# A change to a kernel

A Trainium2 kernel in raw Bass. Each change is traced through the code before it is run; then its result is given, and at the end why.

## The inputs

From the reference program:

~~~python
D_MODEL = 1024
BATCH = 1
SEQ = 256
DEPTH = 1
DEC_BATCH = 8
DEC_SEQ = 4
PAST_LEN = 2048
PAGE_SIZE = 128
POOL_WINDOWS = (2, 4, 8, 16)
POOL_GROUPS = 4
POOL_GROUP_DIM = D_MODEL // 8
D_POOL = POOL_GROUPS * POOL_GROUP_DIM
POOL_BUF = 16 - 1
RET_HEADS = 4
RET_DK = D_MODEL // 8
RET_DV = D_MODEL // 4
D_RET_K = RET_HEADS * RET_DK
D_RET_V = RET_HEADS * RET_DV
RET_CHUNK = 128
ROPE_BASE = 10000.0
IN_WIDTHS = (D_POOL, D_RET_K, D_RET_K, D_RET_V, D_RET_V, D_MODEL, D_MODEL)
D_IN = D_POOL + 2 * D_RET_K + 2 * D_RET_V + 2 * D_MODEL
N_EXPERTS = 64
TOP_K = 8
N_GROUPS = 8
TOPK_GROUPS = 4
D_EXPERT = D_MODEL // 4
ROUTED_SCALE = 2.5
N_MOD = 6
EPS = 1e-6
kernel_name = "hybrid_pool_retention_moe_decode_step"
_drawn_inputs = setup_inputs
def setup_inputs(seed: int = 0) -> dict:
    key = jax.random.key(seed)
    ks = jax.random.split(key, 32)
    nrm = jax.random.normal
    f32 = jnp.float32
    inp = {
        "x_prompt": nrm(ks[0], (BATCH, SEQ, D_MODEL), f32),
        "x_sample": nrm(ks[1], (DEC_BATCH, DEC_SEQ, D_MODEL), f32),
        "c_prompt": nrm(ks[2], (BATCH, D_MODEL), f32),
        "c_sample": nrm(ks[3], (DEC_BATCH, D_MODEL), f32),
        "state_pool": nrm(ks[4], (DEPTH, DEC_BATCH, POOL_BUF, D_POOL), f32),
        "state_ret": 0.5 * nrm(ks[5], (DEPTH, DEC_BATCH, RET_HEADS, RET_DK, RET_DV), f32),
        "w_ada": 0.5 * D_MODEL ** -0.5 * nrm(ks[6], (DEPTH, D_MODEL, N_MOD * D_MODEL), f32),
        "b_ada": 0.01 * nrm(ks[7], (DEPTH, N_MOD * D_MODEL), f32),
        "g_norm1": 1.0 + 0.01 * nrm(ks[8], (DEPTH, D_MODEL), f32),
        "w_in": D_MODEL ** -0.5 * nrm(ks[9], (DEPTH, D_MODEL, D_IN), f32),
        "w_pool_group": POOL_GROUP_DIM ** -0.5 * nrm(ks[10], (DEPTH, POOL_GROUPS, POOL_GROUP_DIM, POOL_GROUP_DIM), f32),
        "pool_scale": 1.0 + 0.1 * nrm(ks[11], (DEPTH, D_POOL), f32),
        "w_branch_pool": D_POOL ** -0.5 * nrm(ks[12], (DEPTH, D_POOL, D_MODEL), f32),
        "w_branch_ret": D_RET_V ** -0.5 * nrm(ks[13], (DEPTH, D_RET_V, D_MODEL), f32),
        "w_out": D_MODEL ** -0.5 * nrm(ks[14], (DEPTH, D_MODEL, D_MODEL), f32),
        "g_norm2": 1.0 + 0.01 * nrm(ks[15], (DEPTH, D_MODEL), f32),
        "w_router": D_MODEL ** -0.5 * nrm(ks[16], (DEPTH, D_MODEL, N_EXPERTS), f32),
        "b_router": 0.01 * nrm(ks[17], (DEPTH, N_EXPERTS), f32),
        "w_exp_gate": D_MODEL ** -0.5 * nrm(ks[18], (DEPTH, N_EXPERTS, D_MODEL, D_EXPERT), f32),
        "w_exp_up": D_MODEL ** -0.5 * nrm(ks[19], (DEPTH, N_EXPERTS, D_MODEL, D_EXPERT), f32),
        "w_exp_down": D_EXPERT ** -0.5 * nrm(ks[20], (DEPTH, N_EXPERTS, D_EXPERT, D_MODEL), f32),
        "w_sh_gate": D_MODEL ** -0.5 * nrm(ks[21], (DEPTH, D_MODEL, D_EXPERT), f32),
        "w_sh_up": D_MODEL ** -0.5 * nrm(ks[22], (DEPTH, D_MODEL, D_EXPERT), f32),
        "w_sh_down": D_EXPERT ** -0.5 * nrm(ks[23], (DEPTH, D_EXPERT, D_MODEL), f32),
        "g_final": 1.0 + 0.01 * nrm(ks[24], (D_MODEL,), f32),
    }
    return inp
def setup_inputs(seed=0):
    import zlib
    import numpy as np
    out = dict(_drawn_inputs(seed))
    spreads = {}
    factors = {}
    for name, (base, spread) in spreads.items():
        noise = np.random.default_rng([zlib.crc32(name.encode()), seed]).standard_normal(out[name].shape)
        drawn = base * np.exp(spread * noise) if base else spread * noise
        out[name] = __import__('jax').numpy.asarray(drawn.astype(out[name].dtype))
    for name, factor in factors.items():
        out[name] = (out[name] * factor).astype(out[name].dtype)
    return out
~~~

## The kernel

This version passes the check below. Parts that the changes do not touch are left out, as marked.

~~~python
from contextlib import ExitStack
import numpy as np
import concourse.bass as bass
from concourse import mybir
ALU = mybir.AluOpType
ACT = mybir.ActivationFunctionType
F32 = mybir.dt.float32
F32R = mybir.dt.float32r
I32 = mybir.dt.int32
AX_X = mybir.AxisListType.X
P = 128
D = 1024
KD = D // P
SEQ, DEC_B, DEC_L = 256, 8, 4
NS = DEC_B * DEC_L
T = SEQ + NS
TOK = [(0, P), (P, P), (SEQ, NS)]
# ... lines 18 to 20 left out
G = 4
DV = 256
CHUNK = 128
NMOD = 6
NSEQ = 1 + DEC_B
CQ = 32
AC = 4 * 512
E = 64
# ... lines 29 to 35 left out
C_ID, C_SWAP, C_ONES = 0, P, 2 * P
# ... lines 37 to 42 left out
C_KDEC = C_ICNT + G * 16
C_KDECS = C_KDEC + G
# ... lines 45 to 69 left out
NCH = E + 40
MIN_Q, MAX_Q = MID // 4, (MID + MAX_OVER) // 4
Z_U, Z_Q, Z_K, Z_G, Z_A, Z_B = 0, 4, 8, 12, 20, 28
NZ = 36
V_ADA, V_G1, V_G2, V_GF, V_PS = 0, 48, 56, 64, 72
NV = 76
# ... lines 76 to 93 left out
def shape_constants():
# ... lines 95 to 105 left out
    ks = P ** -0.5
# ... lines 107 to 133 left out
def bcast(ap, at, n):
    wide = ap.unsqueeze(at)
    shape = list(wide.shape)
    shape[at] = n
    return wide.broadcast_to(shape)
def build(nc, consts, x_prompt, x_sample, c_prompt, c_sample, state_pool, state_ret, w_ada, b_ada, g_norm1,
# ... lines 140 to 145 left out
    with ExitStack() as ctx:
        def sb(name, shape):
            return ctx.enter_context(nc.sbuf_tensor(name, shape, F32))
        def sb_r(name, shape):
            return ctx.enter_context(nc.sbuf_tensor(name, shape, F32R))
        def sem(name):
            return ctx.enter_context(nc.semaphore(name))
        xT = sb("xT", [P, KD, T])
        hT = sb("hT", [P, KD, T])
        cst = sb("cst", [P, NC_COLS])
        modT = sb("modT", [P, NMOD * KD, NSEQ])
        vecT = sb("vecT", [P, NV])
        cT = sb("cT", [P, KD, CQ])
        rstd = sb("rstd", [P, T])
        wpg = sb("wpg", [P, G, P])
        wrt = sb("wrt", [P, KD, E])
        brow = sb("brow", [P, E])
        eps_col = sb("eps_col", [P, 1])
        mixer = ExitStack()
        def mb(name, shape):
            return mixer.enter_context(nc.sbuf_tensor(name, shape, F32))
# ... lines 167 to 173 left out
        S = mb("S", [P, G, DEC_B, DV])
        scratch = mb("scratch", [P, 5100])
        v = mb("v", [P, 3, D])
        zT = mb("zT", [P, NZ, T])
# ... lines 178 to 198 left out
        yh = sb_r("yh", [P, D])
        yl = sb_r("yl", [P, D])
# ... lines 201 to 209 left out
        xs = sb_r("xs", [P, D])
        pt = [sb_r(f"pt{j}", [P, T]) for j in range(2)]
        gslot = [sb(f"gslot{j}", [P, 1]) for j in range(2)]
        keyc = sb("keyc", [P, 3, NCH])
        gatec = sb("gatec", [P, 3, NCH])
# ... lines 215 to 217 left out
        def rb(name, shape):
            return routing.enter_context(nc.sbuf_tensor(name, shape, F32))
        hidS = rb("hidS", [P, 2, T])
        sgS = rb("sgS", [P, 2, T])
        keyT = rb("keyT", [E, T + NS])
        gateT = rb("gateT", [E, T])
        selc = rb("selc", [E, NCH])
        selb = rb("selb", [E, NCH])
# ... lines 226 to 229 left out
        w_gu[4] = sb("w_gu4", [P, 2, KD, DE])
# ... lines 231 to 234 left out
        ident = cst[:, C_ID:C_ID + P]
        swap = cst[:, C_SWAP:C_SWAP + P]
        ones = cst[:, C_ONES:C_ONES + P]
        xin = scratch[:, 0:3 * D].rearrange("p (t d) -> p t d", t=3)
        gs2 = cT[:, :, 0:NSEQ]
# ... lines 240 to 251 left out
        squares = scratch[:, 0:KD * T].rearrange("p (r t) -> p r t", r=KD)
        QW = DEC_B * (NS + DEC_L)
# ... lines 254 to 259 stand in the diff
        free = [sem(f"free{i}") for i in range(8)]
        class Tiles:
            def __init__(self):
                self.n = 0
            def take(self, k=1):
                a = self.n
                self.n += k
                return a if k == 1 else range(a, a + k)
# ... lines 268 to 292 left out
        mready = [sem(f"mready{i}") for i in range(8)]
        mfree = [sem(f"mfree{i}") for i in range(8)]
        class Fills:
# ... lines 296 to 298 left out
            def on(self, b):
                self.count[b] += 1
                return b, self.count[b] - 1
            def take(self, k=1):
                got = [self.on((self.n + j) % 8) for j in range(k)]
                self.n += k
                return got[0] if k == 1 else got
        M = Fills()
        B_ADA, B_MOD = 0, 1
# ... lines 308 to 327 left out
            x_a += ring_of_six(4)
            x_ss += [ring_of_six(4) for h in range(2)]
# ... lines 330 to 353 stand in the diff
        class Turn:
            placed = 0
# ... lines 356 to 392 left out
        M.count = [n + (N_LH - 2) * per[b] for b, n in enumerate(M.count)]
# ... lines 394 to 400 left out
        before = list(M.count)
# ... lines 402 to 407 left out
        M.count = before
# ... lines 409 to 421 left out
        def m_fill_wait(pe, f, q=None):
            if f[1] > 0:
                pe.wait_ge(mfree[f[0]], later(f, q))
        def m_read_wait(eng, f, q=None):
            eng.wait_ge(mready[f[0]], later((f[0], f[1] + 1), q))
        def m_drain_wait(eng, f, q=None):
            eng.wait_ge(mfree[f[0]], later((f[0], f[1] + 1), q))
        ld = {k: sem(f"loaded_{k}") for k in ("consts", "x", "small", "pool", "state", "wpg", "router", "tables")}
        ring_in = [sem(f"ring_in{i}") for i in range(RING)]
# ... lines 431 to 437 stand in the diff
        dve_chain = sem("dve_chain")
# ... lines 439 to 446 left out
        n_wo = [n_mix + 11, n_mix + 12]
# ... lines 448 to 457 left out
        def wblk(n):
            return ring[:, slot(n), :].rearrange("p (k c) -> p k c", k=KD)
# ... lines 460 to 476 left out
        def part(n):
            rat[0] += n
            return rwork[:, rat[0] - n:rat[0]]
        def by_token(n):
            return part(3 * n).rearrange("p (t e) -> p t e", t=3)
        sc_s, sc_b, sc_m, sc_r, gates, sel, keys = (by_token(E) for _ in range(7))
# ... lines 483 to 489 stand in the diff
        oE = ework[:, 22:62]
        e_keys, e_above = ework[:, 64:128], ework[:, 128:192]
        def table(at_, n):
            return ctab[:, at_ - C_TIE:at_ - C_TIE + n]
        N_FRONT_STORES = 1 + 2 + 1 + G
        block = ctx.enter_context(nc.Block())
# ... lines 496 to 499 left out
        def _(sp):
            sp.dma_start(cst[:, 0:C_COS], consts[:, 0:C_COS]).then_inc(ld["consts"], 16)
            sp.dma_start(crow[0:1, :], c_prompt).then_inc(ld["small"], 16)
            sp.dma_start(crow[1:NSEQ, :], c_sample).then_inc(ld["small"], 16)
            sp.dma_start(xin[:, 0:2, :], x_prompt[0].rearrange("(t p) d -> p t d", p=P)).then_inc(ld["x"], 16)
            sp.dma_start(xin[0:NS, 2, :], x_sample.rearrange("b l d -> (b l) d")).then_inc(ld["x"], 16)
            for row, src, n in ((V_ADA, b_ada, 48), (V_G1, g_norm1, 8), (V_G2, g_norm2, 8), (V_PS, pool_scale, 4)):
                sp.dma_start(vrow[row:row + n, :], src[0].rearrange("(r c) -> r c", c=P)).then_inc(ld["small"], 16)
# ... lines 508 to 576 left out
            for h in range(G):
                for n in x_ss[h]:
                    m_drain_wait(sp, n)
                sp.dma_start(new_ret_sample[0, :, h].rearrange("b d e -> d b e"), S[:, h, :, :]).then_inc(stored, 16)
            sp.wait_ge(stored, 16 * N_FRONT_STORES)
            sp.dma_start(ctab[:, :], consts[0:E, C_TIE:NC_ALL]).then_inc(ld["tables"], 16)
# ... lines 583 to 585 left out
            m_read_wait(sp, x_n2)
# ... lines 587 to 592 left out
                return routed(sp.value_load(ids[0:1, bass.ds(entry, 1)], min_val=0, max_val=E - 1))
            def load_down(j, wd):
                sp.dma_start(w_dn[j][:, :, :], wd).then_inc(dn_in[j], 16)
            sp.wait_ge(S_["chunks_s"], 2)
            m_drain_wait(sp, m_gatec)
            wg, wu, wd = expert(F_LH + 4)
            load_gate_up(w_gu[4], wg, wu, gu_in[4])
            load_down(4, wd)
            light = [expert(F_LH + j) for j in range(4)]
            for s in range(2):
# ... lines 603 to 654 left out
        def _(pe):
# ... lines 656 to 771 left out
            def filled(ins, n):
                ins.then_inc(mready[n[0]], 1)
            def mout(n):
                return bank[n[0]]
# ... lines 776 to 795 left out
            def features(fills, w, srcT, kt=KD):
                for f, n in enumerate(fills):
                    m_fill_wait(pe, n)
                    for k in range(kt):
                        last = pe.matmul(mout(n)[:, 0:T], w[:, k, f * P:(f + 1) * P], srcT[:, k, :],
                                         start=(k == 0), stop=(k == kt - 1))
                    filled(last, n)
# ... lines 803 to 875 left out
            def state_update(h):
                for n in x_ss[h]:
                    m_fill_wait(pe, n)
                for j in range(2):
                    for r in range(4):
                        rows = slice(r * NS, (r + 1) * NS)
# ... lines 882 to 886 left out
            for n in x_pg:
                m_drain_wait(pe, n)
            wbp = ring[:, slot(n_bp), :].rearrange("p (k c) -> p k c", k=G)
            pe.wait_ge(S_["kbl"], 1)
            for half in range(2):
                features(x_a[4 * half:4 * half + 4], wbp[:, :, half * BC:(half + 1) * BC], hT, kt=G)
                for h in (2 * half, 2 * half + 1):
# ... lines 894 to 935 stand in the diff
                pe.matmul(mout(m_cnt)[0:E, 0:E], ones[0:w, 0:E], sel[0:w, t, :], start=(t == 0), stop=(t == 2))
            for t, (t0, w) in enumerate(TOK):
                last = pe.matmul(mout(m_cnt)[0:E, E:E + 1], sel[0:w, t, :], ones[0:w, 0:1], start=(t == 0), stop=(t == 2))
            filled(last, m_cnt)
            m_fill_wait(pe, m_rank)
            up = cst[:, C_UP:C_UP + P]
            for t, (t0, w) in enumerate(TOK):
                for b in range(t + 1):
# ... lines 944 to 958 stand in the diff
                    m_fill_wait(pe, n)
# ... lines 960 to 971 stand in the diff
            for k in range(KD):
                m_fill_wait(pe, m_sd[k])
                for f in range(2):
# ... lines 975 to 989 stand in the diff
                    f0 = (2 * c + k) * P
                    o = mout(n)[:, k * width:(k + 1) * width]
# ... lines 992 to 996 left out
            def scatter(fills, ks, buf, q):
                for k in ks:
                    m_fill_wait(pe, fills[k], q)
# ... lines 1000 to 1002 left out
            def expert_turn(turn, n_next, q=None):
                for s, kind in enumerate(turn.kinds):
# ... lines 1005 to 1038 left out
                    m_drain_wait(pe, turn.h[s], q)
                    for j in js:
                        pe.wait_ge(dn_in[j], loads_of(turn, kind, q) * 16)
                    for n in turn.c[s]:
                        m_fill_wait(pe, n, q)
                    for f in range(2):
                        for c in range(2):
                            for u in range(ne):
                                last = pe.matmul(mout(turn.c[s][c])[u * ns:(u + 1) * ns, :], hidT[:, f, u * ns:(u + 1) * ns],
                                                 w_dn[js[u]][:, f, c * BC:(c + 1) * BC], start=(f == 0), stop=(f == 1))
                            if f == 1:
                                filled(last, turn.c[s][c])
# ... lines 1051 to 1057 stand in the diff
            t_fixed.a_before = m_a0
            expert_turn(t_fixed, 2)
# ... lines 1060 to 1065 left out
            for n in t_quad.c_before[0]:
                m_drain_wait(pe, n, turns)
            scatter(m_el, range(KD), (t_quad.u0 + 1) % 2, turns)
            m_fill_wait(pe, m_nf, turns)
            for k in range(KD):
                pe.wait_ge(S_["x2_sq"], k + 1)
                last = pe.matmul(mout(m_nf)[:, 0:T], ones, sq2[:, k, :], start=(k == 0), stop=(k == KD - 1))
            filled(last, m_nf)
            for c in range(2):
                pe.wait_ge(S_["yT"], 4 * (c + 1))
# ... lines 1076 to 1082 left out
        def _(act):
            def copy(dst, src, **kw):
                return act.activation(dst, src, ACT.Copy, **kw)
# ... lines 1086 to 1134 left out
            def msrc(n):
                return bank[n[0]]
            def mfreed(ins, n):
                ins.then_inc(mfree[n[0]], 1)
# ... lines 1139 to 1150 left out
            act.activation(squares[:, :, SEQ:T], turned, ACT.Square).then_inc(S_["osq"], 1)
            mfreed(copy(zT[:, Z_Q:Z_Q + KD, SEQ:T], turned), x_ot)
            for g in range(G):
                m_read_wait(act, x_pg[g])
                mfreed(act.activation(hT[:, g, :], msrc(x_pg[g])[:, 0:T], ACT.Copy,
                                      scale=vecT[:, V_PS + g:V_PS + g + 1]), x_pg[g])
            def ada_row(g):
                m_read_wait(act, x_ada[g])
                mfreed(copy(arow_b, msrc(x_ada[g])[:, :]), x_ada[g])
            def m_root(n, mean_of, dst):
                m_read_wait(act, n)
                mfreed(act.activation(dst, msrc(n)[:, 0:T], ACT.Sqrt, scale=1.0 / mean_of, bias=eps_col[:, 0:1]), n)
# ... lines 1163 to 1174 stand in the diff
            for t, (t0, w) in enumerate(TOK):
                for c in range(2):
                    n = m_hx[2 * t + c]
                    m_read_wait(act, n)
                    dst = grouped(xh[:, t, :] if t < 2 else xs[0:NS, :], c)
                    copy(dst, strided(msrc(n)[0:w, :])).then_inc(S_["yh_s"], 1)
            for k in range(KD):
                m_read_wait(act, m_sd[k])
# ... lines 1183 to 1187 left out
            def expert_turn(turn, n_next, q=None):
                for s in range(len(turn.kinds)):
# ... lines 1190 to 1197 left out
                    for c in range(2):
                        n = turn.c[s][c]
                        m_read_wait(act, n, q)
                        act.activation(yh[:, c * BC:(c + 1) * BC], msrc(n)[:, :], ACT.Copy, scale=gslot[buf][:, 0:1])\
                           .then_inc(S_["yh_s"], 1)
# ... lines 1203 to 1213 left out
            mfreed(act.activation(rstd[:, :], msrc(m_nf)[:, 0:T], ACT.Sqrt, scale=1.0 / D, bias=eps_col[:, 0:1]), m_nf)
            for c in range(2):
                for t, (t0, w) in enumerate(TOK):
# ... lines 1217 to 1222 stand in the diff
            def link(ins):
                chain[0] += 1
                ins.then_inc(dve_chain, 1)
                dve.wait_ge(dve_chain, chain[0])
# ... lines 1227 to 1232 left out
            def normed():
                link(dve.reciprocal(rstd[:, :], rstd[:, :]))
                link(dve.tensor_tensor(hT[:, :, :], xT[:, :, :], bcast(rstd[:, :], 1, KD), ALU.mult))
            def modulation_scale(gs, g_at, scale):
                link(dve.scalar_tensor_tensor(gs[:, :, :], modT[:, scale:scale + KD, :], 1.0,
                                              bcast(vecT[:, g_at:g_at + KD], 2, NSEQ), ALU.add, ALU.mult))
            def modulate(gs, shift, modulated):
                hs = toks(hT[:, :, SEQ:T])
                link(dve.tensor_tensor(hs, hs, bcast(gs[:, :, 1:NSEQ], 3, DEC_L), ALU.mult))
                dve.tensor_tensor(hs, hs, bcast(modT[:, shift:shift + KD, 1:NSEQ], 3, DEC_L), ALU.add)
                for k in range(KD):
                    dve.tensor_scalar(hT[:, k, 0:SEQ], hT[:, k, 0:SEQ], gs[:, k, 0:1], modT[:, shift + k, 0:1],
                                      ALU.mult, ALU.add).then_inc(modulated, 1)
            def mod_rows(rows_at, g):
                by_block = lambda ap: ap.rearrange("p (c f) s -> p c f s", c=4)
                rows = slice(16 * g, 16 * g + 16)
# ... lines 1249 to 1293 left out
            for t, (t0, w) in enumerate(TOK):
                read_wait(dve, 0, z_kt[t])
                w = P if t == 2 else w
                dst, dec = (ktok[:, t, :], C_KDEC) if t < 2 else (ktoks, C_KDECS)
# ... lines 1298 to 1334 left out
            def msrc(n):
                return bank[n[0]]
            def mfreed(ins, n):
                ins.then_inc(mfree[n[0]], 1)
# ... lines 1339 to 1368 left out
            def under_gate(h):
# ... lines 1370 to 1374 left out
                dve.tensor_tensor(gg, gg, zT[:, Z_Q + h:Z_Q + h + G + 1:G, :], ALU.mult).then_inc(S_["gated"], 1)
# ... lines 1376 to 1386 left out
            def turned_rows(g):
                m_read_wait(dve, x_mod[g])
                mfreed(mod_rows(msrc(x_mod[g]), 1 + g), x_mod[g])
            for h in range(G):
# ... lines 1391 to 1396 stand in the diff
                    state_added(h - 1)
                    state_added(h)
            for j in range(KD):
                m_read_wait(dve, x_r[j])
                b = zT[:, Z_B + j, :]
                mfreed(dve.tensor_tensor(b, b, msrc(x_r[j])[:, 0:T], ALU.mult), x_r[j])
                m_drain_wait(dve, x_r[j])
                m_drain_wait(dve, x_a[j])
                dve.tensor_tensor(zT[:, Z_A + j, :], zT[:, Z_A + j, :], b, ALU.add).then_inc(S_["merged"], 1)
# ... lines 1406 to 1436 stand in the diff
                    last = dve.max(gtop[:, t, g, :], sc_b[:, t, g * EG:(g + 1) * EG])
            link(last)
            link(dve.tensor_tensor(gsc[:, :, 0:NG], gtop[:, :, :, 0], gtop[:, :, :, 1], ALU.add))
# ... lines 1440 to 1465 left out
            def shared_rows(f):
                m_drain_wait(dve, m_sgu[f])
                m_read_wait(dve, m_sgu[2 + f])
                mfreed(dve.tensor_tensor(hidS[:, f, :], sgS[:, f, :], msrc(m_sgu[2 + f])[:, 0:T], ALU.mult), m_sgu[2 + f])
            dve.wait_ge(ld["tables"], 16)
# ... lines 1471 to 1475 left out
            m_drain_wait(dve, m_cnt)
            link(dve.tensor_scalar(e_above, e_keys, e_key, None, ALU.is_gt))
            link(dve.tensor_reduce(e_rank, e_above, AX_X, ALU.add))
            link(dve.tensor_scalar(selc[:, 0:E], table(C_RANK, E), e_rank, None, ALU.is_equal))
            link(dve.tensor_tensor(e_keys, selc[:, 0:E], table(C_CAP, E), ALU.mult))
            link(dve.tensor_reduce(e_cap, e_keys, AX_X, ALU.add))
# ... lines 1482 to 1488 stand in the diff
            dve.memset(selb[:, 0:E], 0.0)
            over, later, right = selc[:, E:NCH], selb[:, E:NCH], oE
            dve.wait_ge(S_["no_s"], 1)
            link(dve.tensor_scalar(later, cst[0:E, C_OVER:C_OVER + 40], e_ob, None, ALU.subtract))
            link(dve.tensor_scalar(right, later, e_no, None, ALU.is_lt))
# ... lines 1494 to 1500 stand in the diff
            chain[0] += 1
            dve.wait_ge(dve_chain, chain[0])
            mfreed(dve.tensor_copy(ids[:, :], msrc(m_ids)[0:1, 0:NCH]), m_ids)
            link(dve.tensor_reduce(q_n, q_full, AX_X, ALU.add))
            m_drain_wait(dve, m_ids)
# ... lines 1506 to 1508 left out
            m_read_wait(dve, m_rank)
            link(dve.memset(keys, 0.0))
            for t, (t0, w) in enumerate(TOK):
                last = dve.scalar_tensor_tensor(keys[0:w, t, :], msrc(m_rank)[0:w, t * E:(t + 1) * E], KEY0, sel[0:w, t, :],
# ... lines 1513 to 1518 stand in the diff
                    m_read_wait(dve, n)
                    dve.wait_ge(S_["yh_s"], 2 * t + c + 1)
# ... lines 1521 to 1538 stand in the diff
                if before is not None:
                    dve.wait_ge(S_["ohg_s"], before)
# ... lines 1541 to 1562 left out
            def expert_turn(turn, kinds_next, entry_next, q=None):
                for s, kind in enumerate(turn.kinds):
# ... lines 1565 to 1569 left out
                    dve.wait_ge(S_["sg_s"], at(q, 2, turn.u0 + s + 1))
# ... lines 1571 to 1581 left out
                    for c in range(2):
                        n = turn.c[s][c]
                        dve.wait_ge(S_["yh_s"], at(q, 4, 6 + 2 * (turn.u0 + s) + c + 1))
                        cc = slice(c * BC, (c + 1) * BC)
                        mfreed(dve.scalar_tensor_tensor(yl[:, cc], msrc(n)[:, :], gslot[buf][:, 0:1],
# ... lines 1587 to 1596 stand in the diff
            expert_turn(t_fixed, LH, F_LH)
            with dve.Fori(0, N_LH - 1) as i:
# ... lines 1599 to 1604 left out
            for k in range(KD):
                m_drain_wait(dve, m_el[k], turns)
# ... lines 1607 to 1611 left out
            for k in range(KD):
                dve.tensor_tensor(sq2[:, k, :], xT[:, k, :], xT[:, k, :], ALU.mult).then_inc(S_["x2_sq"], 1)
# ... lines 1614 to 1622 left out
def kernel(**inputs):
# ... lines 1624 to 1627 left out
    args = [nc.dram_tensor("consts", arrays["consts"].shape, F32, kind="ExternalInput").ap()]
    for name in _INS:
        arrays[f"in_{name}"] = np.ascontiguousarray(inputs[name])
        args.append(nc.dram_tensor(f"in_{name}", arrays[f"in_{name}"].shape, F32, kind="ExternalInput").ap())
    for i, shape in enumerate(_OUTS):
        args.append(nc.dram_tensor(f"out_{i}", shape, F32, kind="ExternalOutput").ap())
# ... lines 1634 to 1636 left out
~~~

## The check

Each version is built for the chip and then run in the instruction-level simulator with its race detector on. The run must end, and the outputs must be finite and agree with the reference within bounds. A version can fail by a data race, a semaphore race, a deadlock, NaN or inf, wrong values, a read of memory that it has not written, or a refusal by the build. The simulator fills memory that was never written with NaN and refuses most reads of bytes that still belong to an earlier tile.

## Change 1, to the kernel above

~~~diff
--- before.py
+++ after.py
@@ -254,6 +254,13 @@
         qblk = scratch[:, 2304:2304 + G * QW].rearrange("p (h c) -> p h c", h=G)
         kblk = scratch[:, 3456:3456 + 2 * G * P].rearrange("p (j n) -> p j n", j=2)
         otok = scratch[:, 4480:4480 + DV]
+        seq_hot = (zT[0:NSEQ, 8, 0:SEQ], zT[0:NSEQ, 9, 0:NS])
+        shift_rows = zT[0:NSEQ, 10, 0:E]
+        stack = zT[:, 10, E:2 * E]
+        shift_tok = zT[:, 11, 0:3 * E].rearrange("p (t e) -> p t e", t=3)
+        x_g = zT[:, Z_G:Z_G + KD, :]
+        halves = zT[:, Z_B, :]
+        sq_sum = zT[:, Z_B + 1, :]
         sTs = scratch[0:NS, 4736:4736 + G * NS].rearrange("p (h q) -> p h q", h=G)
         bank = [ctx.enter_context(nc.psum_tensor(f"bank{i}", [P, 512], F32)) for i in range(8)]
         ready = [sem(f"ready{i}") for i in range(8)]
@@ -330,24 +337,25 @@
         x_r = ring_of_six(KD)
         x_m = ring_of_six(KD)
         x_n2 = ring_of_six()
-        x_ada, x_mod = [], []
-        for g in range(2):
-            x_ada.append(M.on(B_ADA))
-            x_mod.append(M.on(B_MOD))
-        m_rt = M.take(3)
+        x_ada, x_mod = [M.on(B_ADA)], [M.on(B_MOD)]
+        x_ls, x_lr = M.on(B_MOD), M.on(B_MOD)
+        x_ada.append(M.on(B_ADA))
+        x_mod.append(M.on(B_MOD))
+        x_l0, x_lt = M.on(B_ADA), M.on(B_MOD)
+        M.n = 3
         m_sgu = M.take(2)
         m_cnt = M.take()
         m_rank = M.take()
-        m_sgu.append(M.take())
         m_ob = M.take()
         m_sgu.append(M.take())
         m_ids = M.take()
-        m_hx = M.take(6)
         m_keyT = M.take()
         m_gateT = M.take()
-        m_sd = M.take(KD)
+        m_sgu.append(M.take())
         m_keyc = M.take()
         m_gatec = M.take()
+        m_hx = M.take(6)
+        m_sd = M.take(KD)
         m_a0 = M.take(4)
         B_GU, B_T, B_C = 0, 1, 2
         B_RING = (3, 4, 5, 6, 7)
@@ -431,7 +439,8 @@
         stored = sem("stored")
         S_ = {}
         for name in ("eps", "ada_used", "xT_sq", "h1", "rot", "qd_s", "pm", "kbl", "osq", "qblk",
-                     "gated", "merged", "x1_sq", "h2", "router_set", "x2_sq", "yT", "gates_s", "yh_s", "sg_s", "xh_s", "y_staged",
+                     "gated", "merged", "x1_p", "xg_p", "xg_s", "x1_sq", "acc_s", "stack", "ls_s", "lr_s", "l0_s", "lt_s", "logit",
+                     "rstd_s", "h2_m", "h2_p", "h2_s", "scored", "cleared", "router_set", "x2_sq", "yT", "gates_s", "yh_s", "sg_s", "xh_s", "y_staged",
                      "tile_hi", "tile_lo", "x_hi", "x_lo",
                      "sel_s", "no_s", "chunks_s", "tables_s", "oh_s", "ohg_s", "zero_s"):
             S_[name] = sem(name)
@@ -483,7 +492,7 @@
         gtop = part(3 * NG * 8).rearrange("p (t g e) -> p t g e", t=3, g=NG)
         gsc, grep = by_token(12), by_token(12)
         gsort, gmask, gfill, etop = (by_token(8) for _ in range(4))
-        wsum, winv = part(3), part(3)
+        wsum, winv, cols_rstd = part(3), part(3), part(3)
         e_no, e_ob, e_key, e_rank, e_cap, e_cnt, e_more = (ework[:, j:j + 1] for j in range(7))
         e_full = ework[:, 8:12]
         q_full, q_n = ework[0:1, 12:21], ework[0:1, 21:22]
@@ -894,42 +903,76 @@
                     state_update(h)
             slab(4)
             slab(5)
+            pe.wait_ge(ld["router"], 32)
+            m_drain_wait(pe, x_mod[0])
+            m_fill_wait(pe, x_ls)
+            for k in range(KD):
+                last = pe.matmul(mout(x_ls)[0:NSEQ, 0:E], modT[:, 3 * KD + k, :], wrt[:, k, :],
+                                 start=(k == 0), stop=(k == KD - 1))
+            filled(last, x_ls)
             pe.wait_ge(S_["gated"], G)
             for j in range(2):
                 arrived(pe, n_br[j])
                 features(x_r[4 * j:4 * j + 4], wblk(n_br[j]), zT[:, Z_G:Z_G + KD, :])
                 if j == 0:
+                    pe.wait_ge(S_["stack"], 3)
+                    m_drain_wait(pe, x_ls)
+                    m_fill_wait(pe, x_lr)
+                    for t, (t0, w) in enumerate(TOK):
+                        hot = seq_hot[0][:, t0:t0 + w] if t < 2 else seq_hot[1]
+                        last = pe.matmul(mout(x_lr)[0:w, t * E:(t + 1) * E], hot, shift_rows, start=True, stop=True)
+                    filled(last, x_lr)
                     slab(6)
                     slab(7)
             turn_rows(1)
             pe.wait_ge(S_["merged"], KD)
+            def router_pair(k):
+                if k == 0:
+                    m_fill_wait(pe, x_l0)
+                pe.wait_ge(S_["xg_p"], k + 2)
+                pe.wait_ge(S_["xg_s"], k + 2)
+                for r in range(2):
+                    last = pe.matmul(mout(x_l0)[r * E:(r + 1) * E, 0:T], wrt[:, k + r, :], x_g[:, k + r, :],
+                                     start=(k == 0), stop=(k == KD - 2))
+                if k == KD - 2:
+                    filled(last, x_l0)
             for j in range(2):
                 arrived(pe, n_wo[j])
-                features(x_m[4 * j:4 * j + 4], wblk(n_wo[j]), zT[:, Z_A:Z_A + KD, :])
+                for f in range(4):
+                    at_ = 4 * j + f
+                    features(x_m[at_:at_ + 1], wblk(n_wo[j])[:, :, f * P:(f + 1) * P], zT[:, Z_A:Z_A + KD, :])
+                    if at_ in (3, 5, 7):
+                        router_pair(at_ - 3)
             m_fill_wait(pe, x_n2)
-            for k in range(KD):
-                pe.wait_ge(S_["x1_sq"], k + 1)
-                last = pe.matmul(mout(x_n2)[:, 0:T], ones, zT[:, k, :], start=(k == 0), stop=(k == KD - 1))
-            filled(last, x_n2)
-            pe.wait_ge(ld["router"], 32)
+            pe.wait_ge(S_["acc_s"], KD - 2)
+            pe.matmul(mout(x_n2)[:, 0:T], ones, sq_sum, start=True, stop=False)
+            pe.wait_ge(S_["x1_sq"], KD)
+            filled(pe.matmul(mout(x_n2)[:, 0:T], ones, zT[:, KD - 1, :], start=False, stop=True), x_n2)
+            router_pair(KD - 2)
+            m_fill_wait(pe, x_lt)
+            m_drain_wait(pe, x_l0)
             for t, (t0, w) in enumerate(TOK):
-                m_fill_wait(pe, m_rt[t])
-                for k in range(KD):
-                    if t == 0:
-                        pe.wait_ge(S_["h2"], k + 1)
-                    last = pe.matmul(mout(m_rt[t])[0:w, 0:E], hT[:, k, t0:t0 + w], wrt[:, k, :],
-                                     start=(k == 0), stop=(k == KD - 1))
-                filled(last, m_rt[t])
-            def shared_gate_up(i):
+                pe.matmul(mout(x_lt)[0:w, t * E:(t + 1) * E], halves[:, t0:t0 + w], stack, start=True, stop=True)
+            m_drain_wait(pe, x_n2)
+            for t, (t0, w) in enumerate(TOK):
+                last = pe.matmul(mout(x_lt)[0:w, 3 * E + t:3 * E + t + 1], rstd[0:1, t0:t0 + w], ones[0:1, 0:1],
+                                 start=True, stop=True)
+            filled(last, x_lt)
+            def shared_gate_up(i, k0, k1):
                 m, f = divmod(i, 2)
-                m_fill_wait(pe, m_sgu[i])
-                for k in range(KD):
+                if k0 == 0:
+                    m_fill_wait(pe, m_sgu[i])
+                for k in range(k0, k1):
+                    if i == 0:
+                        pe.wait_ge(S_["h2_p"], k + 1)
+                        pe.wait_ge(S_["h2_s"], k + 1)
                     last = pe.matmul(mout(m_sgu[i])[:, 0:T], sh_gu[:, m, k, f * P:(f + 1) * P],
                                      hT[:, k, :], start=(k == 0), stop=(k == KD - 1))
-                filled(last, m_sgu[i])
+                if k1 == KD:
+                    filled(last, m_sgu[i])
             pe.wait_ge(shared_in[0], 32)
-            for i in range(2):
-                shared_gate_up(i)
+            shared_gate_up(0, 0, KD)
+            shared_gate_up(1, 0, 2)
             pe.wait_ge(S_["sel_s"], 1)
             m_fill_wait(pe, m_cnt)
             for t, (t0, w) in enumerate(TOK):
@@ -944,15 +987,34 @@
                     last = pe.matmul(mout(m_rank)[0:w, t * E:(t + 1) * E], (up if b == t else ones)[0:TOK[b][1], 0:w],
                                      sel[0:TOK[b][1], b, :], start=(b == 0), stop=(b == t))
             filled(last, m_rank)
-            shared_gate_up(2)
+            shared_gate_up(1, 2, 4)
             pe.wait_ge(S_["no_s"], 1)
             m_fill_wait(pe, m_ob)
             filled(pe.matmul(mout(m_ob)[0:E, 0:1], cst[0:E, C_UP:C_UP + E], e_no, start=True, stop=True), m_ob)
-            shared_gate_up(3)
+            shared_gate_up(1, 4, KD)
             pe.wait_ge(S_["tables_s"], 1)
             m_fill_wait(pe, m_ids)
             pe.matmul(mout(m_ids)[0:1, 0:NCH], cst[0:E, C_ENUM:C_ENUM + 1], selc[:, :], start=True, stop=True)
             filled(pe.matmul(mout(m_ids)[0:1, NCH:NCH + 1], ones[0:E, 0:1], e_no, start=True, stop=True), m_ids)
+            shared_gate_up(2, 0, 4)
+            m_drain_wait(pe, m_rank)
+            for n, rows in ((m_keyT, keys), (m_gateT, gates)):
+                m_fill_wait(pe, n)
+                for t, (t0, w) in enumerate(TOK):
+                    last = pe.transpose(mout(n)[0:E, t0:t0 + w], rows[0:w, t, :], ident[0:w, 0:w])
+                filled(last, n)
+            shared_gate_up(2, 4, KD)
+            for n, rows in ((m_keyc, keyT), (m_gatec, gateT)):
+                m_fill_wait(pe, n)
+                m_drain_wait(pe, m_keyT if n == m_keyc else m_gateT)
+                for t, (t0, w) in enumerate(TOK):
+                    w = 2 * NS if t == 2 and n == m_keyc else w
+                    o = mout(n)[0:w, t * NCH:(t + 1) * NCH]
+                    last = pe.matmul(o, rows[:, t0:t0 + w], selc[:, :], start=True, stop=(n != m_keyc))
+                    if n == m_keyc:
+                        last = pe.matmul(o, ones[0:E, 0:w], selb[:, :], start=False, stop=True)
+                filled(last, n)
+            shared_gate_up(3, 0, KD)
             for t, (t0, w) in enumerate(TOK):
                 for c in range(2):
                     n = m_hx[2 * t + c]
@@ -960,12 +1022,6 @@
                     for k in range(4):
                         last = pe.transpose(mout(n)[0:w, k * P:(k + 1) * P], hT[:, 4 * c + k, t0:t0 + w], ident)
                     filled(last, n)
-            m_drain_wait(pe, m_rank)
-            for n, rows in ((m_keyT, keys), (m_gateT, gates)):
-                m_fill_wait(pe, n)
-                for t, (t0, w) in enumerate(TOK):
-                    last = pe.transpose(mout(n)[0:E, t0:t0 + w], rows[0:w, t, :], ident[0:w, 0:w])
-                filled(last, n)
             pe.wait_ge(shared_in[1], 16)
             m_drain_wait(pe, m_sgu[2])
             m_drain_wait(pe, m_sgu[3])
@@ -975,15 +1031,6 @@
                     last = pe.matmul(mout(m_sd[k])[:, 0:T], sh_dn[:, f, k * P:(k + 1) * P], hidS[:, f, :],
                                      start=(f == 0), stop=(f == 1))
                 filled(last, m_sd[k])
-            for n, rows in ((m_keyc, keyT), (m_gatec, gateT)):
-                m_fill_wait(pe, n)
-                for t, (t0, w) in enumerate(TOK):
-                    w = 2 * NS if t == 2 and n == m_keyc else w
-                    o = mout(n)[0:w, t * NCH:(t + 1) * NCH]
-                    last = pe.matmul(o, rows[:, t0:t0 + w], selc[:, :], start=True, stop=(n != m_keyc))
-                    if n == m_keyc:
-                        last = pe.matmul(o, ones[0:E, 0:w], selb[:, :], start=False, stop=True)
-                filled(last, n)
             def gather(n, c, width, q=None):
                 m_fill_wait(pe, n, q)
                 for k in range(2):
@@ -1051,7 +1098,7 @@
             turns = load_turns(pe)
             for n in m_hx:
                 m_drain_wait(pe, n)
-            pe.wait_ge(S_["zero_s"], 1)
+            pe.wait_ge(S_["zero_s"], 4)
             pe.wait_ge(S_["oh_s"], 1)
             for c in range(4):
                 gather(m_a0[c], c, 2 * P)
@@ -1163,12 +1210,31 @@
             ada_row(0)
             for h in range(G):
                 m_root(x_hn[h], DV, zT[:, Z_U + h, :])
+            act.wait_ge(S_["gated"], G)
+            m_read_wait(act, x_ls)
+            mfreed(copy(shift_rows, msrc(x_ls)[0:NSEQ, 0:E]), x_ls)
+            m_read_wait(act, x_lr)
+            copy(shift_tok[:, 0:2, :].rearrange("p t e -> p (t e)"), msrc(x_lr)[:, 0:2 * E])
+            mfreed(copy(shift_tok[0:NS, 2, :], msrc(x_lr)[0:NS, 2 * E:3 * E]), x_lr)
             ada_row(1)
+            act.wait_ge(S_["stack"], 4)
+            for k in range(KD):
+                act.wait_ge(S_["x1_p"], k + 1)
+                act.activation(x_g[:, k, 0:SEQ], xT[:, k, 0:SEQ], ACT.Copy, scale=gs2[:, k, 0:1])\
+                   .then_inc(S_["xg_p"], 1)
             m_root(x_n2, D, rstd[:, :])
+            m_read_wait(act, x_l0)
+            mfreed(copy(halves, msrc(x_l0)[:, 0:T]), x_l0)
+            act.activation(zT[:, Z_B + 2, 0:1], eps_col[:, 0:1], ACT.Sigmoid)
+            act.wait_ge(S_["logit"], 1)
+            m_drain_wait(act, x_lt)
             act.wait_ge(S_["router_set"], 1)
-            for t, (t0, w) in enumerate(TOK):
-                m_read_wait(act, m_rt[t])
-                mfreed(act.activation(sc_s[0:w, t, :], msrc(m_rt[t])[0:w, 0:E], ACT.Sigmoid), m_rt[t])
+            act.activation(sc_s[:, 0:2, :], sc_m[:, 0:2, :], ACT.Sigmoid).then_inc(S_["scored"], 1)
+            act.activation(sc_s[0:NS, 2, :], sc_m[0:NS, 2, :], ACT.Sigmoid).then_inc(S_["scored"], 1)
+            for k in range(KD):
+                act.wait_ge(S_["h2_m"], k + 1)
+                act.activation(hT[:, k, 0:SEQ], hT[:, k, 0:SEQ], ACT.Identity, bias=modT[:, 3 * KD + k, 0:1])\
+                   .then_inc(S_["h2_p"], 1)
             for f in range(2):
                 m_read_wait(act, m_sgu[f])
                 mfreed(act.activation(sgS[:, f, :], msrc(m_sgu[f])[:, 0:T], ACT.Silu), m_sgu[f])
@@ -1217,6 +1283,28 @@
                     n = m_y[3 * c + t]
                     m_read_wait(act, n, turns)
                     copy(ystage[0:w, t, c * BC:(c + 1) * BC], msrc(n)[0:w, :]).then_inc(S_["y_staged"], 1)
+        @block.gpsimd
+        def _(pool):
+            pool.wait_ge(S_["rstd_s"], 1)
+            by_seq = lambda ap: ap.rearrange("p (b l) -> p b l", b=DEC_B)
+            for k in range(KD + 1):
+                if k < KD:
+                    pool.tensor_tensor(hT[:, k, :], x_g[:, k, :], rstd[:, :], ALU.mult).then_inc(S_["h2_m"], 1)
+                if k > 0:
+                    pool.wait_ge(S_["h2_m"], k)
+                    ks = hT[:, k - 1, SEQ:T]
+                    pool.tensor_tensor(by_seq(ks), by_seq(ks), bcast(modT[:, 3 * KD + k - 1, 1:NSEQ], 2, DEC_L),
+                                       ALU.add).then_inc(S_["h2_s"], 1)
+            pool.wait_ge(mready[m_sgu[0][0]], m_sgu[0][1] + 1)
+            pool.memset(keyc[:, :, :], 0.0).then_inc(S_["cleared"], 1)
+            pool.memset(gatec[:, :, :], 0.0).then_inc(S_["cleared"], 1)
+            pool.memset(pt[1][:, :].bitcast(F32), 0.0).then_inc(S_["zero_s"], 1)
+            pool.wait_ge(S_["zero_s"], 1)
+            pool.memset(xs[2 * NS:P, :].bitcast(F32), 0.0).then_inc(S_["zero_s"], 1)
+            pool.wait_ge(S_["zero_s"], 2)
+            pool.wait_ge(mready[m_sgu[3][0]], m_sgu[3][1] + 1)
+            pool.memset(yh[:, :].bitcast(F32), 0.0).then_inc(S_["zero_s"], 1)
+            pool.memset(yl[:, :].bitcast(F32), 0.0).then_inc(S_["zero_s"], 1)
         @block.vector
         def _(dve):
             chain = [0]
@@ -1391,6 +1479,12 @@
                 under_gate(h)
                 if h == 0:
                     turned_rows(0)
+                if h == G - 1:
+                    dve.wait_ge(S_["gated"], G)
+                    dve.tensor_copy(seq_hot[0], ident[0:NSEQ, 0:1].broadcast_to([NSEQ, SEQ])).then_inc(S_["stack"], 1)
+                    dve.tensor_copy(seq_hot[1].rearrange("s (b l) -> s b l", b=DEC_B),
+                                    bcast(ident[0:NSEQ, 1:NSEQ], 2, DEC_L)).then_inc(S_["stack"], 1)
+                    dve.tensor_tensor(stack, ident[:, 0:E], ident[:, E:2 * E], ALU.add).then_inc(S_["stack"], 1)
                 if h % 2 == 1:
                     for j in range(2 * (h - 1), 2 * (h - 1) + 4):
                         a_gated(j)
@@ -1406,31 +1500,50 @@
             turned_rows(1)
             for g in range(2):
                 m_drain_wait(dve, x_mod[g])
-            def residual(z, k, gate, last_sem):
+            dve.scalar_tensor_tensor(gs2[:, :, :], modT[:, 4 * KD:5 * KD, :], 1.0,
+                                     bcast(vecT[:, V_G2:V_G2 + KD], 2, NSEQ), ALU.add, ALU.mult).then_inc(S_["stack"], 1)
+            by_seq = lambda ap: ap.rearrange("p (b l) -> p b l", b=DEC_B)
+            def residual(z, k):
                 m_read_wait(dve, z)
                 m = msrc(z)
-                tmp = zT[:, 8 + k, SEQ:T]
-                dve.scalar_tensor_tensor(xT[:, k, 0:SEQ], m[:, 0:SEQ], modT[:, gate + k, 0:1], xT[:, k, 0:SEQ],
-                                         ALU.mult, ALU.add)
-                mfreed(dve.tensor_tensor(tmp.rearrange("p (b l) -> p b l", b=DEC_B),
-                                         m[:, SEQ:T].rearrange("p (b l) -> p b l", b=DEC_B),
-                                         bcast(modT[:, gate + k, 1:NSEQ], 2, DEC_L), ALU.mult), z)
+                tmp = zT[:, Z_B + 3, NS * k:NS * (k + 1)]
+                dve.scalar_tensor_tensor(xT[:, k, 0:SEQ], m[:, 0:SEQ], modT[:, 2 * KD + k, 0:1], xT[:, k, 0:SEQ],
+                                         ALU.mult, ALU.add).then_inc(S_["x1_p"], 1)
+                mfreed(dve.tensor_tensor(by_seq(tmp), by_seq(m[:, SEQ:T]),
+                                         bcast(modT[:, 2 * KD + k, 1:NSEQ], 2, DEC_L), ALU.mult), z)
                 m_drain_wait(dve, z)
                 link(dve.tensor_tensor(xT[:, k, SEQ:T], xT[:, k, SEQ:T], tmp, ALU.add))
-                dve.tensor_tensor(zT[:, k, :], xT[:, k, :], xT[:, k, :], ALU.mult).then_inc(last_sem, 1)
+                dve.tensor_tensor(zT[:, k, :], xT[:, k, :], xT[:, k, :], ALU.mult).then_inc(S_["x1_sq"], 1)
+                dve.tensor_tensor(by_seq(x_g[:, k, SEQ:T]), by_seq(xT[:, k, SEQ:T]),
+                                  bcast(gs2[:, k, 1:NSEQ], 2, DEC_L), ALU.mult).then_inc(S_["xg_s"], 1)
+                if 0 < k < KD - 1:
+                    dve.wait_ge(S_["x1_sq"], k + 1)
+                    if k > 1:
+                        dve.wait_ge(S_["acc_s"], k - 1)
+                    dve.tensor_tensor(sq_sum, zT[:, 0, :] if k == 1 else sq_sum, zT[:, k, :], ALU.add)\
+                       .then_inc(S_["acc_s"], 1)
+            dve.wait_ge(S_["merged"], KD)
+            dve.wait_ge(S_["stack"], 4)
             for k in range(KD):
-                residual(x_m[k], k, 2 * KD, S_["x1_sq"])
-            modulation_scale(gs2, V_G2, 4 * KD)
-            m_drain_wait(dve, x_n2)
-            normed()
-            modulate(gs2, 3 * KD, S_["h2"])
+                residual(x_m[k], k)
             dve.wait_ge(stored, 16 * N_FRONT_STORES)
-            dve.memset(sc_s[:, :, :], 0.5).then_inc(S_["router_set"], 1)
-            for t in range(3):
-                m_drain_wait(dve, m_rt[t])
-            dve.wait_ge(ld["router"], 32)
             dve.memset(gsc[:, :, 8:12], LOW)
             dve.memset(etop[:, :, :], LOW)
+            dve.memset(sc_s[:, :, :], 0.5).then_inc(S_["router_set"], 1)
+            m_read_wait(dve, x_lt)
+            dve.reciprocal(cols_rstd[:, 0:2], msrc(x_lt)[:, 3 * E:3 * E + 2]).then_inc(S_["lt_s"], 1)
+            dve.reciprocal(cols_rstd[0:NS, 2:3], msrc(x_lt)[0:NS, 3 * E + 2:3 * E + 3]).then_inc(S_["lt_s"], 1)
+            dve.wait_ge(S_["lt_s"], 2)
+            for t, (t0, w) in enumerate(TOK):
+                last = dve.scalar_tensor_tensor(sc_m[0:w, t, :], msrc(x_lt)[0:w, t * E:(t + 1) * E], cols_rstd[0:w, t:t + 1],
+                                                shift_tok[0:w, t, :], ALU.mult, ALU.add)
+                if t == 1:
+                    last.then_inc(S_["logit"], 1)
+            mfreed(last, x_lt)
+            m_drain_wait(dve, x_lt)
+            dve.reciprocal(rstd[:, :], rstd[:, :]).then_inc(S_["rstd_s"], 1)
+            dve.wait_ge(S_["scored"], 2)
+            dve.wait_ge(ld["router"], 32)
             link(dve.tensor_tensor(sc_b, sc_s, bcast(brow[:, :], 1, 3), ALU.add))
             for t in range(3):
                 for g in range(NG):
@@ -1482,7 +1595,6 @@
             link(dve.tensor_tensor(e_more, e_cnt, e_cap, ALU.subtract))
             link(dve.tensor_scalar(e_full, cst[0:E, C_FULL:C_FULL + 4], e_more, None, ALU.is_lt))
             dve.tensor_reduce(e_no, e_full, AX_X, ALU.add).then_inc(S_["no_s"], 1)
-            shared_rows(0)
             m_read_wait(dve, m_ob)
             mfreed(dve.tensor_copy(e_ob, msrc(m_ob)[0:E, 0:1]), m_ob)
             m_drain_wait(dve, m_ob)
@@ -1494,7 +1606,6 @@
             link(dve.scalar_tensor_tensor(over, later, 0.0, right, ALU.is_ge, ALU.mult))
             link(dve.tensor_scalar(later, later, -float(C), e_cap, ALU.mult, ALU.subtract))
             dve.tensor_tensor(later, later, over, ALU.mult).then_inc(S_["tables_s"], 1)
-            shared_rows(1)
             m_read_wait(dve, m_ids)
             dve.tensor_scalar(q_full, cst[0:1, C_QUAD:C_QUAD + 9], msrc(m_ids)[0:1, NCH:NCH + 1], None, ALU.is_lt)\
                .then_inc(dve_chain, 1)
@@ -1513,6 +1624,19 @@
                                                 ALU.add, ALU.mult)
                 if t == 2:
                     mfreed(last, m_rank)
+            m_read_wait(dve, m_keyT)
+            dve.tensor_copy(keyT[:, 0:T], msrc(m_keyT)[0:E, 0:T])
+            mfreed(dve.tensor_copy(keyT[:, T:T + NS], msrc(m_keyT)[0:E, SEQ:T]), m_keyT)
+            m_read_wait(dve, m_gateT)
+            mfreed(dve.tensor_copy(gateT[:, :], msrc(m_gateT)[0:E, 0:T]), m_gateT)
+            shared_rows(0)
+            dve.wait_ge(S_["cleared"], 2)
+            for n, dst in ((m_keyc, keyc), (m_gatec, gatec)):
+                m_read_wait(dve, n)
+                dve.tensor_copy(dst[:, 0:2, :].rearrange("p t c -> p (t c)"), msrc(n)[:, 0:2 * NCH])
+                w = 2 * NS if n == m_keyc else NS
+                mfreed(dve.tensor_copy(dst[0:w, 2, :], msrc(n)[0:w, 2 * NCH:3 * NCH]), n)
+            shared_rows(1)
             for t, (t0, w) in enumerate(TOK):
                 for c in range(2):
                     n = m_hx[2 * t + c]
@@ -1521,18 +1645,6 @@
                     hi, lo = (xh[:, t, :], xl[:, t, :]) if t < 2 else (xs[0:NS, :], xs[NS:2 * NS, :])
                     mfreed(dve.tensor_tensor(grouped(lo, c), strided(msrc(n)[0:w, :]),
                                              grouped(hi, c).bitcast(F32), ALU.subtract), n)
-            m_read_wait(dve, m_keyT)
-            dve.tensor_copy(keyT[:, 0:T], msrc(m_keyT)[0:E, 0:T])
-            mfreed(dve.tensor_copy(keyT[:, T:T + NS], msrc(m_keyT)[0:E, SEQ:T]), m_keyT)
-            m_read_wait(dve, m_gateT)
-            mfreed(dve.tensor_copy(gateT[:, :], msrc(m_gateT)[0:E, 0:T]), m_gateT)
-            dve.memset(keyc[:, :, :], 0.0)
-            link(dve.memset(gatec[:, :, :], 0.0))
-            for n, dst in ((m_keyc, keyc), (m_gatec, gatec)):
-                m_read_wait(dve, n)
-                dve.tensor_copy(dst[:, 0:2, :].rearrange("p t c -> p (t c)"), msrc(n)[:, 0:2 * NCH])
-                w = 2 * NS if n == m_keyc else NS
-                mfreed(dve.tensor_copy(dst[0:w, 2, :], msrc(n)[0:w, 2 * NCH:3 * NCH]), n)
             m_drain_wait(dve, m_keyc)
             m_drain_wait(dve, m_gatec)
             def one_hot(turn, kinds, entry, before):
@@ -1587,10 +1699,6 @@
                                                         yh[:, cc].bitcast(F32), ALU.mult, ALU.subtract), n)
             for n in m_sd:
                 m_drain_wait(dve, n)
-            dve.memset(pt[1][:, :].bitcast(F32), 0.0)
-            dve.memset(yh[:, :].bitcast(F32), 0.0)
-            dve.memset(xs[2 * NS:P, :].bitcast(F32), 0.0)
-            dve.memset(yl[:, :].bitcast(F32), 0.0).then_inc(S_["zero_s"], 1)
             one_hot(t_fixed, MM, 0, None)
             gated_one_hot("mid", 0, 0, 1)
             turns = load_turns(dve)
~~~

### Trace

1. The diff, in order.
 - Names are laid over `zT`: `seq_hot` (features 8, 9), `shift_rows` and `stack` (10), `shift_tok` (11), `x_g` (12..19), `halves` (28), `sq_sum` (29).
 - Fills: `m_rt` goes; `x_ls`, `x_lr`, `x_lt` join bank 1 and `x_l0` bank 0; `M.n = 3`; the routing fills are reordered.
 - About eighteen semaphores are added, and `cols_rstd` takes 3 columns of `rwork`.
 - PE: shift logits, router pairs, shorter mean square, `x_lt`, split shared matmuls, earlier keyT, gateT, keyc, gatec; `zero_s` target 4.
 - ACT: shift copies, prompt `x_g`, `halves`, batched sigmoid, prompt shift.
 - Pool: a new block with h2 and memsets.
 - DVE: one-hots, early `gs2`, new residual, logits; memsets removed and reads moved.

2. Do the new `zT` names overwrite live data? `under_gate(h)` reads features 4+h and 8+h, so 8..11 are live until the last gate. DVE writes `seq_hot` and `stack` after `dve.wait_ge(S_["gated"], G)`, and ACT writes `shift_rows` after its own wait for G. Columns 0:64 and 64:128 of feature 10 are disjoint, and 3*64 = 192 fits in 288. Features 28..35 are last read by the `merged` adds; DVE waits `merged` KD before any residual. The tmp slices end at 32*8 = 256 of 288. `x_g` overwrites 12..19, last read by PE for `x_r`; `merged` precedes every `x_m`, hence every `x1_p`. Live data is safe.

3. Bank order. Bank 1 on PE: x_mod[0], x_ls, x_lr, x_mod[1], x_lt, m_ids, which is the count order. Bank 0: x_ada[0], x_ada[1], x_l0, m_sgu[2]. From n=3: sgu0 3, sgu1 4, cnt 5, rank 6, ob 7, sgu2 0, ids 1, keyT 2, gateT 3, sgu3 4, keyc 5, gatec 6, hx 7,0..4, sd 5..7,0..4, a0 5,6,7,0. The end is 33, as 33 takes gave before if n started at 0. PE issues in this order per bank.

4. Can the early logits deadlock? PE fills x_ls after draining x_mod[0], which DVE reads at h=0. ACT copies x_ls after `gated` 4, so PE must not need it earlier: PE drains x_ls only after the first `x_r` half, past its own gated wait. `stack` 3 comes from DVE at h=3, which waits on nothing from x_ls or x_lr. ACT then frees x_lr and runs `ada_row(1)`, which `turn_rows(1)` needs. No cycle.

5. Is shift W right? `modT` rows 24..31 lie in rows 16..31, written by `turned_rows(0)`. `gs2` uses rows 32..39, written by `turned_rows(1)` and drained before the op. Prompt one-hot is row 0 and sample one-hot rows 1..8, each over four tokens. `stack` is two 64-row identities, so it adds both halves.

6. Residual by hand. k=0: square only. k=1: waits `x1_sq` 2, sums zT0+zT1, acc 1. k=2: waits `acc_s` 1. k=6: waits 5, gives 6. PE waits KD-2 = 6, then adds zT[7] after `x1_sq` 8. All eight squares are counted. The prompt write is followed by `m_drain_wait` and `link` before the square reads it.

7. Router pairs run at at_ 3, 5, 7 with k = 0, 2, 4, then 6. Each waits `xg_p` and `xg_s` at k+2. Rows 0:64 and 64:128 are different quadrants of bank 0, so the Trainium skill's PSUM page makes each half's start independent. x_m[6] needs x_m[0] freed, which DVE does without waiting on a pair.

8. `x_lt`: every matmul there has start and stop together. The PSUM page states that a start clears bits, not data, so later columns leave earlier ones intact. The rstd row is read after x_n2 drains and holds square roots; DVE takes reciprocals of the columns, waits `lt_s` 2, then scales and adds shifts. The in-place reciprocal of `rstd` follows x_lt being filled, so PE has finished reading it.

9. Sigmoid: ACT waits `logit` 1 (raised at t=1, DVE being FIFO), x_lt's drain (t=2) and `router_set`. It reads only written `sc_m` rows. DVE reads `sc_s` after `scored` 2.

10. Pool h2, k=0: writes hT[0], `h2_m` 1. k=1: writes hT[1], waits 1, adds on hT[0] samples. k=8: waits 8, adds on hT[7]. ACT adds to prompt columns after `h2_m` k+1; the columns are disjoint. Operands are all SBUF, legal for Pool, and per-partition work stays on one core. PE waits both `h2_p` and `h2_s` for all eight within shared_gate_up(0), covering every later hT read.

11. Removed memsets. keyc and gatec are cleared by Pool; DVE waits `cleared` 2 before copying. pt[1], xs[64:128], yh, yl raise `zero_s` to 4, awaited by PE before the first gather. Does ACT write yh earlier? Its writes follow `turn.c` matmuls, issued after that wait. The xs copies use rows 0:64, disjoint. Does DVE or ACT write pt[1] before? The first gated one-hot is called with arguments 0, 0, 1; its body is left out, and the buffer index shown for the fixed turn cannot be settled there.

12. May Pool's targets share bytes with mixer buffers? Pool starts after `rstd_s`, after DVE's `stored` wait, and clears only after sgu0, when all x_g reads have ended. yh and yl wait for sgu3. The DVE memsets of `gsc`, `etop`, `sc_s` now run before x_n2 drains; whether rwork overlaps `zT` is in lines left out, as are rwork's width and the SP loads behind `m_read_wait(sp, x_n2)`.

13. Late chain. PE: cnt, rank, ob, ids, half sgu2, keyT, gateT, sgu2, keyc, gatec, sgu3, hx. DVE: ids, keys, keyT, gateT, shared_rows(0), keyc, gatec, shared_rows(1), hx. gateT's bank 3 needs ACT's Silu on sgu0, issued before. hx1's bank 0 needs shared_rows(0), hx5's bank 4 needs shared_rows(1); both precede hx on DVE. No cycle.

14. No printed line yields a fault. The riskiest accesses are Pool's clears and the early writes to rwork over possibly recycled mixer memory; the first is closed by `pool.wait_ge(mready[m_sgu[0][0]], m_sgu[0][1] + 1)`, the second rests on unseen layout. The forecast is a pass, with a data race the main alternative.

Verdict before the run: it passes the check (chance of passing: 71 in 100).

### Result

The version failed with a data race.

~~~text
RaceCondition: Single-core race (core 0)
WRITE(w_gu4) without proper synchronization with prior op WRITE(sgS) which is Activation instruction #162, but this WRITE is only synchronized with Activation instructions through #161. The current op is SDMA packets on HWDGE queue of SP (qSPDynamicHW) engines 0,1,2,3,4,5,6,7,8,9,10,11,12,13,14,15 (#71 on engine 0).
Prior Instruction I-3778 : ACT Activation wait:S[mready4]>=12 out=[dt.float32@sgS_set+288:[[576, 128], [1, 288]]] in=[dt.float32@bank4_set:[[512, 128], [1, 288]], 0, 1, 0] func=ActivationFunctionType.Silu  update:S[mfree4]++1
Current Instruction I-188 :  SP DMACopy out=[dt.float32@w_gu4_set:[[4096, 128], [1, 2048]], R64[SP_bcreg0_lo:SP_bcreg0_hi]] in=[dt.float32@in_w_exp_gate_set:R[SP_tmp_186][[2048, 128], [1, 2048]], R64[SP_bcreg0_lo:SP_bcreg0_hi]] queue=qSPDynamicHW mode=Copy oob_is_err=True cce_op=AluOpType.bypass single_packet=False ant_dge_precooked=True  update:S[gu_in4]+=16
~~~

## Trying a fix

The message sets SP's DMA into `w_gu4` against ACT's Silu write of `sgS` at byte offset 288*4, the second slab. The Silu waits `mready4` >= 12 and belongs to `m_sgu[1]` in bank 4. The two tensors evidently share bytes. SP waits only for `chunks_s` 2 and `m_drain_wait(sp, m_gatec)`. Before the change PE filled `m_gatec` after `m_sd`, so that drain also proved the shared rows finished. The diff moved the keyc/gatec loop above `shared_gate_up(3, 0, KD)`, and DVE drains gatec after `shared_rows(0)` but before `shared_rows(1)`. SP thus knows ACT only through the first Silu. DVE's use of `sgS` and `hidS`, and PE's reads of `hidS`, are open too. SP must wait for the last `m_sd` fill, which follows them all. That keeps the earlier gatec.

~~~diff
--- before.py
+++ after.py
@@ -605,4 +605,5 @@
             sp.wait_ge(S_["chunks_s"], 2)
             m_drain_wait(sp, m_gatec)
+            m_read_wait(sp, m_sd[KD - 1])
             wg, wu, wd = expert(F_LH + 4)
             load_gate_up(w_gu[4], wg, wu, gu_in[4])
~~~

PE fills `m_sd[7]` after draining `m_sgu[2]` and `m_sgu[3]`, so SP inherits both Silu writes, DVE's products and PE's last `hidS` and hx reads. The gatec drain still covers keyT, gateT, selc and selb. Bank 4's next increments come later on PE, so the count is safe. No cycle appears: the old gatec wait already came after `m_sd`. The remaining risk is a second fault in unseen layout or in later loads, which this race hid. Chance of passing: 76 in 100.

The patched version passed the check.

The run confirms that the added wait closes the reported race and that none other shows; the patched version was not run on a chip. It cures the fault: SP's wait follows the last uses of `sgS` and `hidS`. Given up is the overlap of SP's later loads with the shared-down matmuls, which the kernel before the change did not have either; the earlier gatec stays. That `hidS` shares bytes with `w_gu4` rests on unseen layout.

## Why change 1 failed

Reused bytes need a semaphore path from each earlier use by a compute engine to a new write that another engine, or a DMA issued by another engine, makes. The rule is in the code and the check. The Trainium skill's DMA page adds that DMA engines do not wait on semaphores: the issuing sequencer, here SP, waits before dispatch. Before the change the order of PE's fills supplied that path. A chip could be harmed too: Silu can overwrite weights, or `shared_rows(1)` can read weights.

The trace in hindsight. Step 13 stopped short. Its order and its "No cycle" hold, but it listed "keyc, gatec, sgu3, hx" and "shared_rows(0), keyc, gatec, shared_rows(1)" and tested them only for a cycle. It did not look for other waiters on the drain of `m_gatec`. SP's printed `m_drain_wait(sp, m_gatec)` before `load_gate_up(w_gu[4], wg, wu, gu_in[4])`, with `w_gu[4] = sb("w_gu4", ...)` allocated after the `rb` buffers, pointed to a wait that might release reused memory.

Following that wait back through DVE reaches `m_drain_wait(dve, m_sgu[f])` for f=0 but not for f=1.

Step 12 asked about recycled bytes for Pool's clears and `rwork`, and left the SP loads behind `m_read_wait(sp, x_n2)` open as unprinted. Step 14 then ranked the first two as riskiest, so the printed DMA into `w_gu4` was not examined. Step 14's "No printed line yields a fault" is false: the moved `m_gatec` lines and SP's wait are printed, though the shared bytes are shown only by the message. Step 3's bank count holds, including `m_sgu[1]` on bank 4 and the end at 33. Step 1's "About eighteen" is loose: sixteen semaphore names are new, and `h2` is dropped.

To carry over. When a change moves a fill or its drain earlier, list every engine that waits on it, those that wait only to issue a DMA included, and recheck what that wait used to imply about buffers whose bytes are then reused.
